# Final reduction of the masked-patch loss: scaled squares, a mask matmul for the short chunk, and a lane-wise sum with a VectorE transpose in place of the accumulating mask matmuls

A Trainium2 kernel in Tile, reviewed for correctness before it was run.

## The reference

~~~python
import numpy as np
def setup_inputs():
    batch, num_patches, dim = 32, 196, 768
    mask_ratio = 0.75
    num_masked = int(num_patches * mask_ratio)
    return {
        "pred": np.random.randn(batch, num_masked, dim).astype(np.float32),
        "target": np.random.randn(batch, num_masked, dim).astype(np.float32),
        "norm_pix_loss": True,
    }
def reference(pred: np.ndarray, target: np.ndarray, norm_pix_loss: bool) -> np.ndarray:
    if norm_pix_loss:
        mean = target.mean(axis=-1, keepdims=True)
        var = target.var(axis=-1, keepdims=True)
        target = (target - mean) / np.sqrt(var + 1e-6)
    loss = np.mean((pred - target) ** 2, axis=-1)
    return loss.mean(axis=-1).astype(np.float32)
import numpy as _np_drawn
_drawn = setup_inputs
def setup_inputs():
    _np_drawn.random.seed(312450)
    return _drawn()
~~~

## The kernel before

This version passed the check below.

~~~python
from contextlib import ExitStack
import concourse.bass as bass
import concourse.tile as tile
from concourse import bass_utils, mybir
from concourse._compat import with_exitstack
F32 = mybir.dt.float32
BF16 = mybir.dt.bfloat16
ALU = mybir.AluOpType
ACTF = mybir.ActivationFunctionType
@with_exitstack
def kernel_body(
    ctx: ExitStack,
    tc: tile.TileContext,
    pred: bass.AP,
    target: bass.AP,
    norm_pix_loss: bool,
    out: bass.AP,
):
    nc = tc.nc
    pin = tc.keep_in_program_order
    B, N, D = pred.shape
    eps = 1e-6
    P = 128
    J = P // B
    KJ = (N + J - 1) // J
    KM = N - (J - 1) * KJ
    assert KJ == KM + 1
    RP = B * (J - 1)
    half = D // 2
    BANK = 512
    REST = KM
    pred_f = pred.rearrange("b n d -> (b n) d")
    targ_f = target.rearrange("b n d -> (b n) d")
    def rows_of(c):
        return RP if c == REST else P
    data = ctx.enter_context(tc.tile_pool(name="data", bufs=1))
    work = ctx.enter_context(tc.tile_pool(name="work", bufs=16))
    diffs = ctx.enter_context(tc.tile_pool(name="diffs", bufs=5))
    small = ctx.enter_context(tc.tile_pool(name="small", bufs=8))
    singles = ctx.enter_context(tc.tile_pool(name="singles", bufs=1))
    psum1 = ctx.enter_context(tc.tile_pool(name="psum1", bufs=1, space=bass.MemoryType.PSUM))
    stream = []
    def piece(kind, c0, c1, d0=0, d1=D, q="sw"):
        stream.append((kind, c0, c1, d0, d1, q))
    piece("t", 0, 4, q="hw")
    piece("t", REST, REST + 1, q="hw")
    piece("t", 4, 8)
    piece("t", 8, 12)
    piece("p", REST, REST + 1)
    piece("t", 12, 16)
    piece("t", 16, 24)
    piece("p", 0, 4)
    piece("t", 24, 32)
    piece("p", 4, 12)
    piece("t", 32, 36)
    for c in range(12, 24, 4):
        piece("p", c, c + 4)
    for c in range(24, 32, 2):
        piece("p", c, c + 2)
    for c in range(32, 35):
        piece("p", c, c + 1)
    piece("p", KM - 1, KM, 0, BANK)
    piece("p", KM - 1, KM, BANK, D)
    groups = [(0, 1), (2, 3), (REST,)] + [tuple(range(c, c + 4)) for c in range(4, KM, 4)]
    units = [((c, c + 1), 0, D, "ACT" if c < 16 else "DVE+ACT") for c in range(0, 24, 2)]
    units.insert(2, ((REST,), 0, D, "ACT"))
    units += [((24,), 0, D, "DVE"), ((25,), 0, D, "DVE+ACT")]
    for u in [(c, c + 1) for c in range(26, KM - 4, 2)] + [(c,) for c in range(KM - 4, KM - 1)]:
        units += [(u, 0, BANK, "ACT"), (u, BANK, D, "DVE")]
    units += [((KM - 1,), 0, BANK, "ACT"), ((KM - 1,), BANK, D, "DVE")]
    ops, by_name = [], {}
    def op(name, engine, dur, needs, fn, rank=0.0, early=0.0):
        by_name[name] = len(ops)
        ops.append((name, engine, dur, needs, fn, rank, early))
    tbuf, pbuf, sbuf, rs = {}, {}, {}, {}
    KIND = {"t": tbuf, "p": pbuf}
    def load(kind, c0, c1, d0, d1, q):
        x = targ_f if kind == "t" else pred_f
        n, w = rows_of(c0), d1 - d0
        til = data.tile([P, (c1 - c0) * w], BF16 if q == "sw" else F32, name=f"{kind}{c0}_{d0}")
        src = bass.AP(tensor=x.tensor, offset=x.offset + c0 * D + d0,
                      ap=[[N * D, B], [KJ * D, J - 1 if c0 == REST else J], [1, (c1 - c0) * w]])
        eng = {"hw": nc.sync, "hw2": nc.scalar, "sw": nc.gpsimd}[q]
        pin(eng.dma_start(out=til[:n], in_=src))
        for c in range(c0, c1):
            KIND[kind].setdefault(c, []).append((d0, d1, til, (c - c0) * w))
    land, lanes, clock = {}, {"hw": [], "hw2": [], "sw": []}, 2.3
    for i, (kind, c0, c1, d0, d1, q) in enumerate(stream):
        w = (c1 - c0) * (d1 - d0)
        clock += w * rows_of(c0) / P * 0.915 / D + (0.0 if w >= 4 * D else 0.04)
        lanes[q].append(clock + 1.1)
        for c in range(c0, c1):
            land[kind, c, d0] = clock + 1.1
        k = len(lanes[q])
        op(("load", i), {"hw": "SP", "hw2": "ACT", "sw": "POOL"}[q], 0.6, [], lambda a=stream[i]: load(*a), rank=-1.0,
           early=0.0 if k <= 8 else lanes[q][k - 9] + 0.3)
    def landed(kind, c):
        return max(t for (k, cc, d), t in land.items() if k == kind and cc == c)
    ident = singles.tile([P, P], BF16)
    nident = singles.tile([P, P], BF16)
    mask = singles.tile([P, B], F32)
    mask_rest = singles.tile([P, B], F32)
    eps_t = singles.tile([P, 1], F32)
    def identities():
        for til, v in ((ident, 1.0), (nident, -1.0)):
            pin(nc.gpsimd.memset(til, 0.0))
            pin(nc.gpsimd.affine_select(out=til, in_=til, compare_op=ALU.not_equal, fill=v,
                                        base=0, pattern=[[-1, P]], channel_multiplier=1))
    def masks():
        for m, per, n in ((mask, J, P), (mask_rest, J - 1, RP)):
            pin(nc.gpsimd.memset(m, 1.0 / (N * D)))
            pin(nc.gpsimd.affine_select(out=m[:n], in_=m[:n], compare_op=ALU.is_ge, fill=0.0,
                                        base=0, pattern=[[-per, B]], channel_multiplier=1))
            pin(nc.gpsimd.affine_select(out=m[:n], in_=m[:n], compare_op=ALU.is_ge, fill=0.0,
                                        base=per - 1, pattern=[[per, B]], channel_multiplier=-1))
    op("eps", "DVE", 0.1, [], lambda: pin(nc.vector.memset(eps_t, eps)))
    op("ident", "POOL", 1.3, [], identities, rank=-2.0)
    op("masks", "POOL", 1.3, [], masks, rank=-2.0)
    mvs = {}
    def bn(out, parts):
        n = parts[0].shape[0]
        st = small.tile([P, len(parts), 6], F32, name="st")
        for j, x in enumerate(parts):
            pin(nc.vector.bn_stats(out=st[:n, j, :], in_=x))
        pin(nc.vector.bn_aggr(out=out, in_=st[:n, :len(parts)]))
    def stats(g, i):
        n, K = rows_of(g[0]), len(g)
        if i == 0:
            mvs[g] = small.tile([P, K, 2], F32, name="mv")
        if not norm_pix_loss:
            return
        (_, _, til, o), = tbuf[g[i]]
        bn(mvs[g][:n, i], [til[:n, o + a:o + a + half] for a in (0, half)])
    def root(g):
        n, K = rows_of(g[0]), len(g)
        r = small.tile([P, K], F32, name="r")
        nm = small.tile([P, K], F32, name="nm")
        for i, c in enumerate(g):
            rs[c] = (r[:n, i:i + 1], nm[:n, i:i + 1])
        rs[g] = r
        if not norm_pix_loss:
            pin(nc.vector.memset(r, 1.0))
            pin(nc.vector.memset(nm, 0.0))
            return
        mv = mvs[g]
        pin(nc.scalar.activation(out=r[:n], in_=mv[:n, :, 1], func=ACTF.Sqrt, bias=eps_t[:n], scale=1.0))
        pin(nc.scalar.activation(out=nm[:n], in_=mv[:n, :, 0], func=ACTF.Copy, scale=-1.0))
    def recip(g):
        n = rows_of(g[0])
        if norm_pix_loss:
            pin(nc.vector.reciprocal(out=rs[g][:n], in_=rs[g][:n]))
    for k, g in enumerate(groups):
        for i, c in enumerate(g):
            op(("bn", c), "DVE", 1.26, [], lambda g=g, i=i: stats(g, i), rank=k - 50.0 if c < 36 or c == REST else -1.5, early=landed("t", c))
        op(("root", k), "ACT", 0.55, [("bn", c) for c in g], lambda g=g: root(g), rank=-1.0)
        op(("recip", k), "DVE", 0.2, [("root", k)], lambda g=g: recip(g), rank=-60.0)
    group_of = {c: k for k, g in enumerate(groups) for c in g}
    def normalise(u, c):
        n = rows_of(c)
        if c == u[0]:
            s = work.tile([P, 2 * D], BF16, name="s")
            for m, cc in enumerate(u):
                sbuf[cc] = (s, m * D)
        s, so = sbuf[c]
        (_, _, til, o), = tbuf[c]
        r, nm = rs[c]
        pin(nc.gpsimd.tensor_scalar(out=s[:n, so:so + D], in0=til[:n, o:o + D], scalar1=nm, scalar2=r,
                                    op0=ALU.add, op1=ALU.mult))
    zs = {}
    def pred_of(c, d0):
        x0, _, til, o = next(e for e in pbuf[c] if e[0] <= d0 < e[1])
        return til, o + d0 - x0
    def product(u, d0, w, src, so, eye, first):
        n, z = rows_of(u[0]), zs[u, d0]
        runs = [(0, so, w)] if w % D == 0 else [(k * BANK, so + k * D, w // len(u)) for k in range(len(u))]
        for zo, o, e in runs:
            for a in range(0, e, BANK):
                b = min(e, a + BANK)
                pin(nc.tensor.matmul(z[:n, zo + a:zo + b], eye[:n, :n], src[:n, o + a:o + b],
                                     start=first, stop=not first))
    def wide(u):
        return len(u) == 2 or u[0] == KM - 1
    def sub_target(u, d0, w):
        if u in pairs_pe:
            zs[u, d0] = pools["pairs"].tile([P, 3 * BANK], F32, name="z")
            pairs_pe.remove(u)
        else:
            if "parts" not in pools:
                pools["stack"].close()
                pools["parts"] = ctx.enter_context(tc.tile_pool(name="parts", bufs=2, space=bass.MemoryType.PSUM))
                pools["last"] = ctx.enter_context(tc.tile_pool(name="last", bufs=3, space=bass.MemoryType.PSUM))
            if wide(u):
                zs[u, d0] = pools["parts"].tile([P, 2 * BANK], F32, name="zp")
            else:
                zs[u, d0] = pools["last"].tile([P, BANK], F32, name="zl")
        s, so = sbuf[u[0]]
        product(u, d0, w, s, so + d0, nident, True)
    def add_pred(u, d0, w):
        product(u, d0, w, *pred_of(u[0], d0), ident, False)
    def square_act(u, d0, w, dest):
        n, z = rows_of(u[0]), zs[u, d0]
        pin(nc.scalar.activation(out=z[:n, :w], in_=z[:n, :w], func=ACTF.Square, accum_out=dest[:n]))
    def difference(u, d0, w):
        z = zs[u, d0] = diffs.tile([P, 2 * D], BF16, name="zd")
        s, so = sbuf[u[0]]
        til, o = pred_of(u[0], d0)
        K, e = len(u), w // len(u)
        if e == D:
            x, y, v = z[:, :w], til[:, o:o + w], s[:, so:so + w]
        elif K == 1:
            x, y, v = z[:, :w], til[:, o:o + w], s[:, so + d0:so + d0 + w]
        else:
            x = z[:, :w].rearrange("p (k d) -> p k d", d=e)
            y = til[:, o - d0:o - d0 + K * D].rearrange("p (k d) -> p k d", d=D)[:, :, d0:d0 + e]
            v = s[:, so:so + K * D].rearrange("p (k d) -> p k d", d=D)[:, :, d0:d0 + e]
        pin(nc.vector.tensor_tensor(out=x, in0=y, in1=v, op=ALU.subtract))
    def square_dve(u, d0, w, dest):
        z = zs[u, d0][:, :w]
        pin(nc.vector.scalar_tensor_tensor(out=z, in0=z, scalar=1.0, in1=z, op0=ALU.mult, op1=ALU.mult,
                                           accum_out=dest))
    tail = 6
    n_early = len(units) - 1 - tail
    rl = singles.tile([P, n_early], F32)
    rl_sum = singles.tile([P, 1], F32)
    pairs_pe = [u for u, d0, d1, eng in units if eng == "ACT" and (u[0] == REST or len(u) * (d1 - d0) > 2 * BANK)]
    n_pairs = len(pairs_pe)
    pools = {"stack": ExitStack()}
    pools["pairs"] = pools["stack"].enter_context(tc.tile_pool(name="psum", bufs=2, space=bass.MemoryType.PSUM))
    finals = []
    early_ops, users, dusers, dprev, pusers, lusers, seen = [], [], [], [], [], [], set()
    for k, (u, d0, d1, eng) in enumerate(units):
        w = len(u) * (d1 - d0)
        arrive = max(t for (kk, c, d), t in land.items() if kk == "p" and c in u and d < d1)
        norms = [("norm", c) for c in u]
        for c in u:
            if c not in seen:
                op(("norm", c), "POOL", 1.02, [("recip", group_of[c])], lambda u=u, c=c: normalise(u, c), rank=k)
                seen.add(c)
        if k < len(units) - tail:
            if u[0] == REST:
                dest = singles.tile([P, 1], F32, name="rl_rest")
                finals.append((("sq", k), dest, mask_rest, RP))
            else:
                dest = rl[:, len(early_ops):len(early_ops) + 1]
                early_ops.append(("sq", k))
        else:
            dest = singles.tile([P, 1], F32, name=f"rl{k}")
            finals.append((("sq", k), dest, mask, P))
        if eng in ("DVE", "DVE+ACT"):
            op(("diff", k), "DVE", 0.57 * w / D + 0.05, norms + dusers[-5:-4] + dprev[-1:], lambda u=u, d0=d0, w=w: difference(u, d0, w), rank=-2.0,
               early=arrive)
            dusers.append(("sq", k))
            dprev.append(("diff", k))
            if eng == "DVE":
                op(("sq", k), "DVE", 1.0 * w / D, [("diff", k)],
                   lambda u=u, d0=d0, w=w, dest=dest: square_dve(u, d0, w, dest), rank=-1.0)
            else:
                op(("sq", k), "ACT", 0.65 * w / D + 0.22, [("diff", k)],
                   lambda u=u, d0=d0, w=w, dest=dest: square_act(u, d0, w, dest), rank=k)
            continue
        op(("subt", k), "PE", 0.37 * w / D, norms + (users[-2:-1] if len(users) < n_pairs else users[n_pairs - 1:n_pairs] + (pusers[-2:-1] if wide(u) else lusers[-3:-2])) + ["ident"],
           lambda u=u, d0=d0, w=w: sub_target(u, d0, w), rank=k + 0.0)
        op(("pred", k), "PE", 0.37 * w / D, [("subt", k)], lambda u=u, d0=d0, w=w: add_pred(u, d0, w), rank=k,
           early=arrive)
        op(("sq", k), "ACT", 0.65 * w / D + 0.22, [("pred", k)],
           lambda u=u, d0=d0, w=w, dest=dest: square_act(u, d0, w, dest), rank=k)
        users.append(("sq", k))
        if len(users) > n_pairs:
            (pusers if wide(u) else lusers).append(("sq", k))
    acc = psum1.tile([1, B], F32)
    op("rl_sum", "DVE", 0.2, early_ops, lambda: pin(nc.vector.tensor_reduce(
        out=rl_sum, in_=rl, axis=mybir.AxisListType.X, op=ALU.add)), rank=3.0)
    finals.insert(0, ("rl_sum", rl_sum, mask, P))
    turn = []
    def final(vec, m, n):
        turn.append(n)
        pin(nc.tensor.matmul(acc, vec[:n], m[:n], start=len(turn) == 1, stop=len(turn) == len(finals)))
    for i, (need, vec, m, n) in enumerate(finals):
        op(("final", i), "PE", 0.2, [need, "masks"], lambda v=vec, m=m, n=n: final(v, m, n), rank=90.0,
           early=max(land.values()) + 0.4)
    HOP = 0.15
    free = {e: 0.0 for e in ("SP", "POOL", "DVE", "ACT", "PE")}
    free["ACT"] = 0.0
    end, left, order = {}, list(range(len(ops))), []
    while left:
        best = None
        for i in left:
            name, engine, dur, needs, fn, rank, early = ops[i]
            if any(x not in end for x in needs):
                continue
            t = max([free[engine], early] + [end[x] + (0.0 if ops[by_name[x]][1] == engine else HOP) for x in needs])
            key = (t - (1.0 if name[0] == "root" else 0.0), rank, i)
            if best is None or key < best[0]:
                best = (key, i, t)
        _, i, t = best
        name, engine, dur, needs, fn, rank, early = ops[i]
        free[engine] = end[name] = t + dur
        left.remove(i)
        order.append((t, name, engine))
        fn()
    ob = singles.tile([1, B], F32)
    pin(nc.vector.tensor_copy(out=ob, in_=acc))
    nc.sync.dma_start(out=out, in_=ob[0, :])
_INS = ['pred', 'target', 'norm_pix_loss']
_OUTS = [((32,), 'float32')]
_NUMBERS = {'norm_pix_loss': True}
def kernel(**inputs):
    import numpy as _np
    import concourse.bacc as _bacc
    import concourse.tile as _tile
    from concourse import mybir as _mybir
    from concourse.bass_utils import run_bass_kernel_spmd as _run
    nc = _bacc.Bacc("TRN2", target_bir_lowering=False, num_devices=1)
    arrays, args = {}, []
    for name in _INS:
        if name in _NUMBERS:
            args.append(_NUMBERS[name])
            continue
        a = _np.ascontiguousarray(inputs[name])
        if a.dtype.kind in "iu":
            a = a.astype(_np.int64)
        arrays[f"in_{name}_dram"] = a
        args.append(nc.dram_tensor(f"in_{name}_dram", a.shape, _mybir.dt.from_np(a.dtype), kind="ExternalInput").ap())
    for i, (shape, dtype) in enumerate(_OUTS):
        dt = _mybir.dt.from_np(_np.dtype(dtype))
        args.append(nc.dram_tensor(f"out_{i}_dram", shape, dt, kind="ExternalOutput").ap())
    with _tile.TileContext(nc) as tc:
        kernel_body(tc, *args)
    r = _run(nc, [arrays], core_ids=[0])
    got = tuple(r.results[0][f"out_{i}_dram"] for i in range(len(_OUTS)))
    return got[0]
~~~

## The change

The change takes the chain of mask matmuls off the end of the kernel. The factor 1/(N*D) moves into the squaring instructions, and the 96-row remainder chunk is moved onto the 128-partition layout early by one matmul. The last partial sums are then added per partition on GpSimd and VectorE as they arrive. A 32x32 block transpose and a reduce over J=4 turn the per-partition totals into 32 losses, stored by one small DMA.

~~~diff
--- before.py
+++ after.py
@@ -38,8 +38,9 @@
     diffs = ctx.enter_context(tc.tile_pool(name="diffs", bufs=5))
     small = ctx.enter_context(tc.tile_pool(name="small", bufs=8))
     singles = ctx.enter_context(tc.tile_pool(name="singles", bufs=1))
     psum1 = ctx.enter_context(tc.tile_pool(name="psum1", bufs=1, space=bass.MemoryType.PSUM))
+    mean = 1.0 / (N * D)
     stream = []
     def piece(kind, c0, c1, d0=0, d1=D, q="sw"):
         stream.append((kind, c0, c1, d0, d1, q))
     piece("t", 0, 4, q="hw")
@@ -97,23 +98,22 @@
     def landed(kind, c):
         return max(t for (k, cc, d), t in land.items() if k == kind and cc == c)
     ident = singles.tile([P, P], BF16)
     nident = singles.tile([P, P], BF16)
-    mask = singles.tile([P, B], F32)
-    mask_rest = singles.tile([P, B], F32)
+    mask_rest = singles.tile([P, P], F32)
+    flat = singles.tile([P, 32], F32)
     eps_t = singles.tile([P, 1], F32)
     def identities():
         for til, v in ((ident, 1.0), (nident, -1.0)):
             pin(nc.gpsimd.memset(til, 0.0))
             pin(nc.gpsimd.affine_select(out=til, in_=til, compare_op=ALU.not_equal, fill=v,
                                         base=0, pattern=[[-1, P]], channel_multiplier=1))
     def masks():
-        for m, per, n in ((mask, J, P), (mask_rest, J - 1, RP)):
-            pin(nc.gpsimd.memset(m, 1.0 / (N * D)))
-            pin(nc.gpsimd.affine_select(out=m[:n], in_=m[:n], compare_op=ALU.is_ge, fill=0.0,
-                                        base=0, pattern=[[-per, B]], channel_multiplier=1))
-            pin(nc.gpsimd.affine_select(out=m[:n], in_=m[:n], compare_op=ALU.is_ge, fill=0.0,
-                                        base=per - 1, pattern=[[per, B]], channel_multiplier=-1))
+        pin(nc.gpsimd.memset(mask_rest, 1.0))
+        for base, sign in ((0, -1), (J - 2, 1)):
+            pin(nc.gpsimd.affine_select(out=mask_rest[:RP], in_=mask_rest[:RP], compare_op=ALU.is_ge, fill=0.0,
+                                        base=base, pattern=[[sign * (J - 1), P]], channel_multiplier=-sign * J))
+        pin(nc.gpsimd.memset(flat, 0.0))
     op("eps", "DVE", 0.1, [], lambda: pin(nc.vector.memset(eps_t, eps)))
     op("ident", "POOL", 1.3, [], identities, rank=-2.0)
     op("masks", "POOL", 1.3, [], masks, rank=-2.0)
     mvs = {}
@@ -198,9 +198,10 @@
     def add_pred(u, d0, w):
         product(u, d0, w, *pred_of(u[0], d0), ident, False)
     def square_act(u, d0, w, dest):
         n, z = rows_of(u[0]), zs[u, d0]
-        pin(nc.scalar.activation(out=z[:n, :w], in_=z[:n, :w], func=ACTF.Square, accum_out=dest[:n]))
+        pin(nc.scalar.activation(out=z[:n, :w], in_=z[:n, :w], func=ACTF.Square, scale=mean ** 0.5,
+                             accum_out=dest[:n]))
     def difference(u, d0, w):
         z = zs[u, d0] = diffs.tile([P, 2 * D], BF16, name="zd")
         s, so = sbuf[u[0]]
         til, o = pred_of(u[0], d0)
@@ -215,13 +216,13 @@
             v = s[:, so:so + K * D].rearrange("p (k d) -> p k d", d=D)[:, :, d0:d0 + e]
         pin(nc.vector.tensor_tensor(out=x, in0=y, in1=v, op=ALU.subtract))
     def square_dve(u, d0, w, dest):
         z = zs[u, d0][:, :w]
-        pin(nc.vector.scalar_tensor_tensor(out=z, in0=z, scalar=1.0, in1=z, op0=ALU.mult, op1=ALU.mult,
+        pin(nc.vector.scalar_tensor_tensor(out=z, in0=z, scalar=mean, in1=z, op0=ALU.mult, op1=ALU.mult,
                                            accum_out=dest))
     tail = 6
     n_early = len(units) - 1 - tail
-    rl = singles.tile([P, n_early], F32)
+    rl = singles.tile([P, n_early + 1], F32)
     rl_sum = singles.tile([P, 1], F32)
     pairs_pe = [u for u, d0, d1, eng in units if eng == "ACT" and (u[0] == REST or len(u) * (d1 - d0) > 2 * BANK)]
     n_pairs = len(pairs_pe)
     pools = {"stack": ExitStack()}
@@ -238,15 +239,15 @@
                 seen.add(c)
         if k < len(units) - tail:
             if u[0] == REST:
                 dest = singles.tile([P, 1], F32, name="rl_rest")
-                finals.append((("sq", k), dest, mask_rest, RP))
+                rest = (("sq", k), dest)
             else:
                 dest = rl[:, len(early_ops):len(early_ops) + 1]
                 early_ops.append(("sq", k))
         else:
             dest = singles.tile([P, 1], F32, name=f"rl{k}")
-            finals.append((("sq", k), dest, mask, P))
+            finals.append((("sq", k), dest))
         if eng in ("DVE", "DVE+ACT"):
             op(("diff", k), "DVE", 0.57 * w / D + 0.05, norms + dusers[-5:-4] + dprev[-1:], lambda u=u, d0=d0, w=w: difference(u, d0, w), rank=-2.0,
                early=arrive)
             dusers.append(("sq", k))
@@ -266,19 +267,23 @@
            lambda u=u, d0=d0, w=w, dest=dest: square_act(u, d0, w, dest), rank=k)
         users.append(("sq", k))
         if len(users) > n_pairs:
             (pusers if wide(u) else lusers).append(("sq", k))
-    acc = psum1.tile([1, B], F32)
-    op("rl_sum", "DVE", 0.2, early_ops, lambda: pin(nc.vector.tensor_reduce(
+    acc = psum1.tile([P, 1], F32)
+    op("rest", "PE", 0.3, [rest[0], "masks"], lambda: pin(nc.tensor.matmul(
+        acc, mask_rest[:RP], rest[1][:RP], start=True, stop=True)), rank=90.0)
+    op("rest_sum", "DVE", 0.15, ["rest"], lambda: pin(nc.vector.tensor_copy(out=rl[:, n_early:], in_=acc)), rank=4.0,
+       early=landed("t", KM - 1) + 2.0)
+    op("rl_sum", "DVE", 0.2, early_ops + ["rest_sum"], lambda: pin(nc.vector.tensor_reduce(
         out=rl_sum, in_=rl, axis=mybir.AxisListType.X, op=ALU.add)), rank=3.0)
-    finals.insert(0, ("rl_sum", rl_sum, mask, P))
-    turn = []
-    def final(vec, m, n):
-        turn.append(n)
-        pin(nc.tensor.matmul(acc, vec[:n], m[:n], start=len(turn) == 1, stop=len(turn) == len(finals)))
-    for i, (need, vec, m, n) in enumerate(finals):
-        op(("final", i), "PE", 0.2, [need, "masks"], lambda v=vec, m=m, n=n: final(v, m, n), rank=90.0,
-           early=max(land.values()) + 0.4)
+    total = ["rl_sum", rl_sum]
+    def add(vec):
+        s = singles.tile([P, 1], F32, name=f"sum_{total[0][1]}")
+        pin(nc.gpsimd.tensor_tensor(out=s, in0=total[1], in1=vec, op=ALU.add))
+        total[1] = s
+    for i, (need, vec) in enumerate(finals[:-2]):
+        op(("add", i), "POOL", 0.2, [need, total[0]], lambda v=vec: add(v), rank=91.0)
+        total[0] = ("add", i)
     HOP = 0.15
     free = {e: 0.0 for e in ("SP", "POOL", "DVE", "ACT", "PE")}
     free["ACT"] = 0.0
     end, left, order = {}, list(range(len(ops))), []
@@ -297,11 +302,15 @@
         free[engine] = end[name] = t + dur
         left.remove(i)
         order.append((t, name, engine))
         fn()
-    ob = singles.tile([1, B], F32)
-    pin(nc.vector.tensor_copy(out=ob, in_=acc))
-    nc.sync.dma_start(out=out, in_=ob[0, :])
+    pin(nc.vector.scalar_tensor_tensor(out=flat[:, 0:1], in0=finals[-2][1], scalar=total[1], in1=finals[-1][1],
+                                       op0=ALU.add, op1=ALU.add))
+    rows = singles.tile([P, 32], F32)
+    pin(nc.vector.transpose(rows, flat))
+    ob = singles.tile([P, 32 // J], F32)
+    pin(nc.vector.tensor_reduce(out=ob, in_=rows.rearrange("p (b j) -> p b j", j=J), axis=mybir.AxisListType.X, op=ALU.add))
+    nc.sync.dma_start(out=out.rearrange("(q b) -> q b", q=P // 32), in_=ob[::32])
 _INS = ['pred', 'target', 'norm_pix_loss']
 _OUTS = [((32,), 'float32')]
 _NUMBERS = {'norm_pix_loss': True}
 def kernel(**inputs):
~~~

## The check

The check is the build for the chip, then a run in the instruction-level simulator with its race detector on. The run must end, and the outputs must be finite and agree with the reference within bounds. The ways it can end:

A. it passes
B. a data race: two accesses to the same memory (SBUF, PSUM or DRAM) that nothing orders, a PSUM bank conflict among them
C. a semaphore race: a wait that different increments can meet, or an increment or clear that is not ordered with a wait and can change what the wait sees
D. deadlock or hang: instructions wait on each other for ever, whether the build finds the cycle, the simulator stops, or the run times out
E. NaN or inf turns up in an output or on the way
F. wrong values: finite, but they differ from the reference by more than the check allows
G. a read of memory that was never written or still holds another tile's data, or an access out of bounds
H. the build refuses the kernel: no space, an operand or instruction that the hardware rules do not allow, or a check of the builder such as low-precision accumulation
I. the chip stops the program with an error

## The review, before the run

Sizes: B=32, N=147, D=768, J=4, KJ=37, KM=36, RP=96. `finals` now holds only the six tail units, so `finals[:-2]` produces four `add` operations.

**Running sum on GpSimd (least trust).** Each `add` allocates `s = singles.tile([P, 1], F32, name=f"sum_{total[0][1]}")`. That line runs inside `fn()`, in the list-scheduling `while left` loop. The loop that builds the operations has finished by then, and its last statement left `total[0] = ("add", 3)`. Nothing sets `total[0]` afterwards; `add` only updates `total[1]`. All four tiles are therefore named `sum_3`.

The existing code shows that a name selects the slots. `name="z"` in the two-buffer PSUM pool serves many units, and `data` with `bufs=1` works because each piece has its own name. `singles` has `bufs=1`, so the four `sum_3` tiles share one slot.

The trace of the adds is then:
- add 0 reads `rl_sum` and writes s0, which takes the only slot.
- add 1 is `tensor_tensor(out=s, in0=total[1], ...)`, with `in0` = s0 and `out` = s1.
- s1 needs a slot at that first write, and the only slot belongs to s0.
- s0 is released after its last reader, which is add 1 itself.

The instruction waits for its own completion. This is independent of timing, and `pin` offers no other order. The build's slot allocation should report a deadlock. Distinct names or at least two buffers would remove the cycle.

**Remainder mask.** The two selects keep 4p−3q ≥ 0 and 2+3q−4p ≥ 0, so q = floor(4p/3). For p=3b+j with j in 0..2 this gives q=4b+j, the right image. The largest q is 126, and columns 4b+3 are zero. The full tile is memset first. The matmul reads only `mask_rest[:RP]` and `rest[1][:RP]`, which are the 96 written rows.

**PSUM.** `acc` is [128,1] in its own bank. The other pools use 6 banks, then 4+3=7, so the total is never above 8. One matmul with `start=True, stop=True` writes it. `rest_sum` needs `rest`, and Tile orders the VectorE read after the matmul.

**`rl`.** There are `n_early` early columns plus the last one, which `rest_sum` writes. `rl_sum` needs `early_ops + ["rest_sum"]`, so no column is read unwritten.

**Scaling.** N*D = 112896 = 336², so `scale=mean ** 0.5` is 1/336 before the square. `square_dve` multiplies z by `mean` and then by z. Every unit gets exactly one factor of 1/(N*D). The bf16 outputs become smaller but stay normal, and the sums are in fp32 `accum_out` tiles.

**Other operands of the adds.** Each `add` needs its own square and its predecessor, so emission follows the data. GpSimd reads only SBUF here.

**Ending.** `flat` is zeroed on GpSimd, then column 0 is written on VectorE. Tile orders that pair and the transpose after it. The Trainium skill's page "VectorE: DVE Perf Modes" says the engine transposes 32x32 blocks independently, which is what is wanted. Partition 32q of `rows` holds the totals of partitions 32q..32q+31. Grouping by four gives images 8q..8q+7. `ob[::32]` is [4,8] and matches `out` viewed as `(q b)`. The partition step of 32 is on a DMA operand in dim 0, not on a compute operand. A smaller doubt is whether the builder accepts these new forms.

**Semaphores.** All are generated by Tile; the change adds no manual waits.

Chances: A 9%, B 1%, C 1%, D 81%, E 1%, F 2%, G 2%, H 3%, I 0%.

Forecast: D

## The result

The version deadlocked.

~~~text
DeadlockException: Deadlock detected!
Tile sum_3_573 (needed by I-574, InstTensorTensor from kernel.py::281) is waiting for a slot of tag 'sum_3' (without tag= or offset=, a tile's tag is its name) of pool 'singles' (bufs=1); all of that tag's slots are held by sum_3_570.
If the tiles on a line above must be live at the same time, raise bufs= for their tag or give some of them another tag.
  line 336, in kernel: with _tile.TileContext(nc) as tc:
~~~

## The repair

A later version passed the same check. Against the failing version:

~~~diff
--- before.py
+++ after.py
@@ -277,9 +277,10 @@
         out=rl_sum, in_=rl, axis=mybir.AxisListType.X, op=ALU.add)), rank=3.0)
     total = ["rl_sum", rl_sum]
     def add(vec):
-        s = singles.tile([P, 1], F32, name=f"sum_{total[0][1]}")
+        s = singles.tile([P, 1], F32, name=f"sum{len(total)}")
         pin(nc.gpsimd.tensor_tensor(out=s, in0=total[1], in1=vec, op=ALU.add))
         total[1] = s
+        total.append(s)
     for i, (need, vec) in enumerate(finals[:-2]):
         op(("add", i), "POOL", 0.2, [need, total[0]], lambda v=vec: add(v), rank=91.0)
         total[0] = ("add", i)
~~~

## Why

**Fault.** The running sum gives every link of its chain the same tile name. The line is `s = singles.tile([P, 1], F32, name=f"sum_{total[0][1]}")`, inside `add`. The text suggests a new name per step, but the moment at which it is evaluated prevents that.

The `for` loop over `finals[:-2]` only registers operations, with `lambda v=vec: add(v)`. `v` is bound at that point; `total` is not. After each registration the loop sets `total[0] = ("add", i)`. `finals` holds the six tail units, so `i` runs from 0 to 3 and the loop leaves `total[0]` at `("add", 3)`.

The bodies run later, when the scheduling loop calls `fn()`. By then `total[0][1]` is 3 for every call, and `add` itself changes only `total[1]`. All four tiles are named `sum_3`. The tool prints that tag and states the rule: without `tag=` or `offset=`, a tile's tag is its name. The pool `singles` has `bufs=1`, so the tag has one slot.

**Order of events.**
- The needs list of each add was built at registration and names its predecessor, so the adds run in the order 0, 1, 2, 3.
- Add 0 reads `rl_sum` and writes the first `sum_3` tile, which takes the slot. Only the first tile of the tag can ever get it, so this is the holder, `sum_3_570`.
- Add 1 is the next add in code order. Its `in0=total[1]` is add 0's tile and its `out=s` is a new tile of the same tag. Tiles of one tag are first written in code order, so this is the waiter, `sum_3_573`, needed by `I-574`.
- The holder's slot is released only after all its accessors, and add 1 is one of them. Add 1 needs the slot before it can write, and the slot comes free only after add 1 has read.

The cycle closes through one instruction, so no timing or reordering opens it. The tool names an `InstTensorTensor` at `kernel.py::281`. The repair's hunk begins at line 277, and counting down from there puts the `pin(nc.gpsimd.tensor_tensor(...))` line at 281.

**Repair.** Two lines act together. `name=f"sum{len(total)}"` takes the name from the list's length, and `total.append(s)` makes the list grow with each executed add. The list starts with two entries, so the names are `sum2`, `sum3`, `sum4` and `sum5`: four tags with one slot each. Without the append, the length would stay at 2 and the shared name would return.

This cures the fault. Input and output of each add now have separate storage and no slot is waited for. `total[1]` still carries the latest sum and is what the final `scalar_tensor_tensor` reads; the appended entries serve only as a counter. `total[0] = ("add", i)` is unchanged and was always right for its real purpose, the dependency chain at registration.

The rest of the change had no part in the deadlock: the 128-column remainder mask, the scale in the squares, the block transpose and the strided store. The repair leaves them untouched, and the later version passed the same check.

**Not settled.** Raising the buffers for this tag, the tool's other suggestion, is not run. Two slots should be enough, since of this tag's tiles each step reads only the previous sum.

## On a chip

The failing version never reached a chip or the simulator, because the build stopped while placing tiles. The cycle lies in the builder's slot rule, so this refusal is the only harm shown. This rests on the tool message and the code; nothing shown says how a chip would treat an add that writes over its own input.

## The review in hindsight

The review named the fault, the line and the letter. The deciding step was asking when the name is evaluated: "That line runs inside `fn()`, in the list-scheduling `while left` loop." From there it worked out the final value of `total[0]`, predicted the tag `sum_3` that the tool later printed, and found that add 1 reads the tile whose slot it needs.

It also confirmed from the existing code that names select slots, pointing to `name="z"` and to the distinct names in the one-buffer `data` pool.

Its findings on the remainder mask, PSUM, scaling and the ending agree with the pass of the repaired version, which kept those lines. Of its two remedies, "Distinct names or at least two buffers", the run confirms only the first. No real flaw shows in the argument.

## What to carry to other kernels

When tiles are allocated inside deferred functions, evaluate each tile's name at the time the function runs, not when it is registered. A default argument such as `v=vec` freezes only that one value; a shared list read in the body gives the state it has when the body runs. In a chain where each step reads the previous tile and writes a new one, count the slots of the tag: with one slot, the second step waits for a slot that cannot come free until that step itself has run.
